# A change to a kernel

A Trainium2 kernel in raw Bass. Each change is traced through the code before it is run; then its result is given, and at the end why.

## The inputs

From the reference program:

~~~python
D_MODEL = 1024
BATCH = 1
SEQ = 512
DEPTH = 2
N_MEM = 256
EPS = 1e-6
HEAD_DIM = 128
RET_HEADS = D_MODEL // (2 * HEAD_DIM)
RET_DK = HEAD_DIM
RET_DV = HEAD_DIM
RET_CHUNK = 128
ROPE_BASE = 10000.0
HG_HEADS = D_MODEL // (2 * HEAD_DIM)
HG_DK = HEAD_DIM
HG_DV = HEAD_DIM
HG_CHUNK = 64
F_FLOOR = 1e-6
DSA_HEADS = D_MODEL // HEAD_DIM
DSA_HD = HEAD_DIM
DSA_BRANCHES = ((128, 1), (512, 4), (2048, 16))
DSA_BLOCK = 128
REL_BUCKETS = 32
REL_MAX_DIST = 2048
XA_HEADS = 4
XA_HD = D_MODEL // XA_HEADS
D_FF = ((8 * D_MODEL // 3 + 127) // 128) * 128
CONV_W = 3
N_EVEN = (DEPTH + 1) // 2
N_ODD = DEPTH // 2
EV_SIZES = (RET_HEADS * RET_DK, RET_HEADS * RET_DK, RET_HEADS * RET_DV, RET_HEADS * RET_DV,
            HG_HEADS * HG_DK, HG_HEADS * HG_DK, HG_HEADS * HG_DV, HG_HEADS * HG_DV)
EV_IN = sum(EV_SIZES)
EV_OUT = RET_HEADS * RET_DV + HG_HEADS * HG_DV
OD_IN = 3 * DSA_HEADS * DSA_HD
OD_OUT = DSA_HEADS * DSA_HD
HEAD_DIM_2 = 64
D_ATTN = D_MODEL // 2
def setup_inputs(seed=0):
    out = dict(first_inputs(seed))
    for name, value in second_inputs(seed + 1).items():
        if name != "x":
            out[name + "_2"] = value
    return out
def setup_inputs(seed=0):
    import zlib
    import numpy as np
    out = dict(_drawn_inputs(seed))
    spreads = {}
    factors = {'ev_ret_norm_g': 3.48,
     'ev_hg_norm_g': 3.3,
     'od_q_norm_g': 8.0,
     'od_k_norm_g': 8.0,
     'xa_norm_g': 8.0,
     'xa_mem_norm_g': 6.813,
     'xa_q_norm_g': 8.0,
     'xa_k_norm_g': 8.0,
     'ffn_conv_b': 4.454,
     'q_norm_g_2': 21.444,
     'k_norm_g_2': 8.0,
     'norm_ffn_g_2': 3.242,
     'pool_scale_2': 3.101}
    for name, (base, spread) in spreads.items():
        noise = np.random.default_rng([zlib.crc32(name.encode()), seed]).standard_normal(out[name].shape)
        drawn = base * np.exp(spread * noise) if base else spread * noise
        out[name] = jnp.asarray(drawn.astype(out[name].dtype))
    for name, factor in factors.items():
        out[name] = (out[name] * factor).astype(out[name].dtype)
    return out
~~~

## The kernel

This version passes the check below. Parts that the changes do not touch are left out, as marked.

~~~python
import contextlib
import math
import numpy as np
import concourse.bass as bass
from concourse import mybir
F32 = mybir.dt.float32
F32R = mybir.dt.float32r
I32 = mybir.dt.int32
ALU = mybir.AluOpType
ACT = mybir.ActivationFunctionType
AX = mybir.AxisListType
P = 128
S = 512
M = 256
D = 1024
KT = D // P
ST = S // P
# ... lines 18 to 21 left out
UNIT = 2048
P1 = {}
for _name, _n in (("mix", KT), ("xa", KT), ("mem", KT), ("xq", 2), ("xk", 2), ("ffn", KT),
                  ("cw", 3 * FT), ("cb", FT)):
    P1[_name] = (sum(n for _, n in P1.values()), _n)
P1_N = sum(n for _, n in P1.values())
PX = {}
for _name, _n in (("ret", 4), ("hg", 4), ("lb", 12), ("oq", 1), ("ok", 1)):
    PX[_name] = (sum(n for _, n in PX.values()), _n)
PX_N = sum(n for _, n in PX.values())
P2 = {}
for _name, _n in (("mix", KT), ("q", 1), ("k", 1), ("cw", 6), ("ps", KT), ("ffn", KT)):
# ... lines 34 to 40 stand in the diff
LAG = 3
PV_LAG = 5
HG_CHUNK = 64
E_W = 640
CHAIN_2, CHAIN_P = 111, 12
def tables():
    t = np.arange(S, dtype=np.float32)
    half = P // 2
    inv = (1.0 / (np.float32(10000.0) ** (np.arange(half, dtype=np.float32) / half))).astype(np.float32)
    ang = (t[None, :] * inv[:, None]).astype(np.float32).astype(np.float64)
    cos, sin = np.cos(ang), np.sin(ang)
    rot = np.stack([np.concatenate([cos, cos]), np.concatenate([sin, -sin])], 1)
    j = np.arange(P)[:, None]
# ... lines 54 to 84 left out
        self.base, self.off = 0, 0
# ... lines 86 to 94 left out
class Counts:
    def __init__(self, eng, chain_sem=None):
        self.eng, self.sem = eng, chain_sem
        self.job = Pos()
        self.unit = Pos()
# ... lines 100 to 107 left out
        self.row = Pos()
# ... lines 109 to 117 left out
    def link(self, ins):
        ins.then_inc(self.sem, 1)
# ... lines 120 to 123 left out
        before = {k: (pos.base, pos.off) for k, pos in self.all.items()}
# ... lines 125 to 129 left out
        for k, (base, off) in before.items():
# ... lines 131 to 134 left out
def program(nc, a, out, scratch):
    ctx = contextlib.ExitStack()
    with ctx:
        WS_T = 44
        base = (nc.sbuf_base + 31) // 32 * 32
        ws = ctx.enter_context(nc.sbuf_tensor("ws", [P, WS_T, S], F32))
        assert nc.sbuf_base - base == WS_T * S * 4
        wsr = nc.alloc_sbuf_tensor_at("wsr", [P, WS_T, S], F32R, offset=base)
        def sb(name, shape, dt=F32):
            return ctx.enter_context(nc.sbuf_tensor(name, shape, dt))
        def sem(name):
            return ctx.enter_context(nc.semaphore(name))
# ... lines 147 to 179 left out
        G = ctx.enter_context(nc.psum_tensor("G", [P, 4, S], F32))
        psS = ctx.enter_context(nc.psum_tensor("psS", [P, 2, S], F32))
        psT = ctx.enter_context(nc.psum_tensor("psT", [P, 2, S], F32))
# ... lines 183 to 187 left out
        MEMT, MH, ML, KX, MV, XQ, XP, XPT = 0, 4, 8, 12, 16, 20, 28, 32
        XOL, XOH = 0, 36
        OQ, OK, OV, OE, OP, OPT = 0, 8, 16, 24, 32, 36
        FQ, FK, FV, FP, CDEC, FNC, FPT, CX, CB, CC, PX_, PINV, PL = 0, 4, 8, 12, 42, 16, 24, 32, 34, 36, 38, 40, 42
# ... lines 192 to 206 left out
        ov = flat(OV, 8).rearrange("p (t c) -> p t c", c=D)
# ... lines 208 to 217 left out
        job_done, job_free, piece_done = sem("job_done"), sem("job_free"), sem("piece_done")
        act_read = sem("act_read")
# ... lines 220 to 225 left out
        s_done, mx_ready, p_exp, p_ready = sem("s_done"), sem("mx_ready"), sem("p_exp"), sem("p_ready")
# ... lines 227 to 263 left out
        def _(sp):
            for m in range(4):
                sp.dma_start(x[:, 2 * m:2 * m + 2, :], a["x"][:, 2 * m:2 * m + 2, :]).then_inc(x_in[m], 16)
            sp.dma_start(raw[:, 0, :], a["units"][0]).then_inc(raw_in[0], 16)
            for dst, s_ in ((par1[:], a["par1"]), (parx[:], a["parx"]), (par2[:], a["par2"]), (fb[:], a["fb"]),
                            (causal[:], a["causal"]), (hmask[:], a["hg_masks"])):
                sp.dma_start(dst, s_).then_inc(par_in, 16)
            sp.dma_start(raw[:, 1, :], a["units"][1]).then_inc(raw_in[1], 16)
            with sp.Fori(1, (N_UNITS + 2) // 2) as i:
                for j in range(2):
                    sp.wait_ge(wl_ready, i * 2 + (j - 1))
                    sp.dma_start(raw[:, j, :], a["units"][i * 2 + j]).then_inc(raw_in[j], 16)
            for m in range(4):
                sp.wait_ge(job_free, JOBS_ALL - 1 + m)
# ... lines 278 to 280 left out
        def _(pe):
            c = Counts(pe)
            def take_unit():
                pe.wait_ge(wl_ready, c.unit.v + 1)
            def take_job():
                pe.wait_ge(job_free, c.job.v + 1)
            def end_job(mm):
                mm.then_inc(job_done, 1)
                c.job.off += 1
            def passes(o, w0, w1, op, k, cols, first, last, swap=False):
                u = c.unit.p
                for n, (w, h) in enumerate(((wH, op[0]), (wH, op[1]), (wL, op[0]))):
                    wt, mv = w[:, u, w0:w1], h[:, k, cols]
                    mm = pe.matmul(o, mv if swap else wt, wt if swap else mv,
                                   start=first and n == 0, stop=last and n == 2)
                return mm
# ... lines 297 to 385 left out
            def first_jobs(spread_out=True):
                def first(k):
                    pe.wait_ge(rl_ready, c.rw.v + k + 1)
                    if k == KT - 1:
                        total()
                def second(k):
                    if k == 2 and spread_out:
                        spread()
# ... lines 394 to 406 stand in the diff
                        wait(pe, pt_ready, c.row.v + (r - 1))
                        for kt in range(nk(r)):
                            mm = pe.transpose(psT[:, r % 2, kt * P:kt * P + P], probs(r)[:, kt * P:kt * P + P],
                                              ident[:])
                        mm.then_inc(t_done, 1)
# ... lines 412 to 422 stand in the diff
            pd_op = (wsr[:, PX_:PX_ + 2, :], wsr[:, PL:PL + 2, :])
            cv_op = (wsr[:, CC:CC + 2, :], wsr[:, CB:CB + 2, :])
            xo_op = (wsr[:, XOH:XOH + KT, :], wsr[:, XOL:XOL + KT, :])
            mg_op = (wsr[:, MGH:MGH + KT, :], wsr[:, MGL:MGL + KT, :])
            at_op = (wsr[:, FQ:FQ + 4, :], wsr[:, FK:FK + 4, :])
            def ffn():
                first_jobs()
                with c.repeat(FT // 2 - 1, job=2, unit=2):
                    plain(h_op)
                    plain(h_op)
# ... lines 433 to 453 left out
            for l in range(2):
                if l == 0:
# ... lines 456 to 463 left out
                    pe.wait_ge(job_free, c.job.v + 2)
                    for s_ in range(18):
                        if s_ < 16:
                            h, jb = s_ // 4, s_ % 4
                            wait(pe, rp_ready, s_ - 1)
# ... lines 469 to 480 left out
                    pe.wait_ge(job_free, c.job.v + 2)
# ... lines 482 to 537 left out
                else:
                    for j in range(12):
                        if j == 0:
                            first_jobs(False)
                        elif 1 < j < 8:
                            plain(h_op)
                        elif j >= 8:
                            token_major(h_op)
# ... lines 546 to 548 left out
                            spread()
                            spread()
                    def score(r):
# ... lines 552 to 560 stand in the diff
                    pe.wait_ge(job_free, c.job.v + 2)
                    residual(h_op, mem=True)
                pe.wait_ge(nl_ready, c.nrm.v + 8)
                c.nrm.off += 8
                for j in range(8):
# ... lines 566 to 569 left out
                    if 1 <= j <= 4:
                        stats("pair", j - 1, ntt=2)
                for j in range(4):
                    plain(h_op, operand=normed if j == 0 else None)
                    spread(w=M)
                    if j:
                        stats("pair", j - 1)
                c.nrm.off += 8
                stats("pair", 3)
                def score(r):
                    h, qt = r // ST, r % ST
                    for t in range(2):
# ... lines 582 to 591 stand in the diff
                attention(16, lambda r: 2, lambda r: ws[:, XP + r % 4, 0:M], score, pv, 1, p_exp)
                pe.wait_ge(job_free, c.job.v + 2)
# ... lines 594 to 600 stand in the diff
                        token_major(h_op)
                    elif j > 1:
# ... lines 603 to 616 stand in the diff
                        take_job()
                    mm = pe.matmul(G[:, c.job.p * 2 + h % 2, :], ident[0:8, h:h + 1].to_broadcast([8, P]),
                                   ws[0:8, CDEC, :], start=True, stop=True)
                    if h % 2 == 1:
                        end_job(mm)
                def score(r):
                    h, qt = r // ST, r % ST
                    lo = 64 * (h % 2)
# ... lines 625 to 647 stand in the diff
                take_unit()
                for jj in range(4):
                    take_job()
                    end_job(two_tiles(cv_op, range(2), ncol=D, a0=2 * jj))
                c.unit.off += 1
                for n in range(4):
                    plain(h_op)
                for jj in range(4):
                    if jj % 2 == 0:
                        take_unit()
                    take_job()
                    end_job(two_tiles(at_op, range(4), ncol=512, a0=2 * (jj % 2)))
# ... lines 660 to 669 left out
        def _(act):
            c = Counts(act, act_chain)
            activation = nc.scalar.activation
            def split(done=job_done, count=None):
                g = c.unit
                act.wait_ge(raw_in[g.p], (g.base + (g.off - g.p)) * 8 + 16)
                if count is not None:
                    act.wait_ge(done, count)
                activation(wH[:, g.p, :], raw[:, g.p, :], ACT.Copy).then_inc(wh_ready, 1)
                g.off += 1
            def step(read=None, unit=True):
                act.wait_ge(job_done, c.job.v + 1)
                g = G[:, c.job.p * 2:c.job.p * 2 + 2, :]
                if read:
                    read(g)
                c.job.off += 1
                if unit:
                    split(job_done, c.job.v)
# ... lines 688 to 702 left out
            def residual(pieces=False, mem=None, gain=None):
# ... lines 704 to 708 left out
                for jj in range(4):
                    if pieces:
                        for n in range(2):
                            act.wait_ge(piece_done, c.piece.v + 1)
                            c.piece.off += 1
                            split(piece_done, c.piece.v)
                    c.job.off += 1
                    act.wait_ge(job_free, c.job.v + 2)
                    if gain:
                        for k in (2 * jj, 2 * jj + 1):
                            activation(hH[:, k, :], x[:, k, :], ACT.Identity, scale=gain(k)).then_inc(rh_ready, 1)
                            c.rw.off += 1
                    square(x[:, 2 * jj:2 * jj + 2, :])
# ... lines 722 to 728 stand in the diff
                    step(store(out_h(n_out), ACT.Copy), unit=False)
                    n_out += 1
                for s_ in range(rows + LAG):
                    if s_ < rows:
                        act.wait_ge(mx_ready, c.row.v + (s_ + 1))
                        exp(s_).then_inc(p_exp, 1)
                    r = s_ - LAG
# ... lines 736 to 743 stand in the diff
                out()
                c.row.off += rows
                c.lay.off += 1
            def exp_plain(r, p_):
                return activation(p_, p_, ACT.Exp, bias=mxt[:, r % 4:r % 4 + 1], accum_out=den[:, r % 4:r % 4 + 1])
            def copy_rows(pt, n):
                def copy(r):
                    h, qt = r // ST, r % ST
                    k = n(r)
                    return activation(pt[:, h % 2, 0:k, qt * P:qt * P + P],
                                      psT[:, r % 2, 0:k * P].rearrange("p (k q) -> p k q", q=P), ACT.Copy)
                return copy
            def ffn(l, gain):
                def pair_step(i):
                    act.wait_ge(job_free, c.job.v + 3)
                    if l is not None:
                        for t in range(2):
                            ins = activation(sq[:, 0, t, :], tn[:, t, :], ACT.Identity,
                                             bias=par1[:, l, bass.ds(i * 2 + (P1["cb"][0] + t), 1)],
                                             scale=par1[:, l, bass.ds(i * 2 + (P1["cw"][0] + 2 * FT + t), 1)])
                        ins.then_inc(act_y, 1)
# ... lines 765 to 800 left out
            for l in range(2):
                if l == 0:
# ... lines 803 to 839 left out
                    for m in range(2):
                        c.job.off += 1
                        act.wait_ge(job_free, c.job.v + 2)
                        square(ws[:, OS2 + 2 * m:OS2 + 2 * m + 2, :])
                    heads(h_tiles[4:8])
                else:
# ... lines 846 to 854 left out
                    probs = lambda r: ws[:, OP + r % 4, 0:(r % ST + 1) * P]
# ... lines 856 to 864 left out
                def exp(r):
                    return activation(xprobs(r), psS[:, r % 2, 0:M], ACT.Exp, bias=mxt[:, r % 4:r % 4 + 1],
                                      scale=rsq[:, r:r + 1], accum_out=den[:, r % 4:r % 4 + 1])
                attention(16, None, xprobs, exp, copy_rows(xpt, lambda r: 2),
                          lambda m: wsr[:, XOH + 2 * m:XOH + 2 * m + 2, :], 1)
                residual(gain=lambda k: col1(l, "ffn", k))
                ffn(l, (lambda k: col1(1, "mix", k)) if l == 0 else (lambda k: col2("mix", k)))
# ... lines 872 to 884 stand in the diff
                def pool_heads():
                    act.wait_ge(pd_ready, c.lay.v - 2)
# ... lines 887 to 895 stand in the diff
                            act.wait_ge(job_free, c.job.v + 3)
                            store(ws[:, GATE + 2 * jj:GATE + 2 * jj + 2, :], ACT.Sigmoid)(
                                ws[:, GATE + 2 * jj:GATE + 2 * jj + 2, :])
# ... lines 899 to 901 left out
                activation(wsr[:, CC:CC + 2, :], ws[:, CX:CX + 2, :], ACT.Copy).then_inc(cvh_ready, 1)
                gates()
                for jj in range(4):
                    step(unit=jj == 3)
# ... lines 906 to 916 left out
        def _(dve):
            c = Counts(dve, dve_chain)
            V = nc.vector
            def split():
                g = c.unit
                dve.wait_ge(wh_ready, g.v + 1)
                V.tensor_tensor(wL[:, g.p, :], raw[:, g.p, :], wH[:, g.p, :].bitcast(F32), ALU.subtract)\
                    .then_inc(wl_ready, 1)
                g.off += 1
            def step(read=None, unit=True, act_too=False):
                dve.wait_ge(job_done, c.job.v + 1)
                if act_too:
                    dve.wait_ge(act_read, c.ar.v + 1)
                    c.ar.off += 1
                g = G[:, c.job.p * 2:c.job.p * 2 + 2, :]
                if read:
                    read(g)
                else:
                    dve.wait_ge(job_free, c.job.v + 2)
                    V.memset(tick[:], 0.0).then_inc(job_free, 1)
                c.job.off += 1
                if unit:
                    split()
            def store(dst, form=lambda g: g, mul=None):
                def read(g):
                    if mul is None:
                        V.tensor_copy(dst, form(g)).then_inc(job_free, 1)
                    else:
                        V.tensor_scalar(dst, form(g), mul, None, ALU.mult).then_inc(job_free, 1)
                return read
            quarters = lambda g: g.rearrange("p a (b c) -> p (a b) c", c=256)
            def squared(m, read):
                def both(g):
# ... lines 950 to 973 left out
            def rstd_raw(pairs, dst, dup, count):
                n = 32 // (4 * dup)
                rows = lambda t: t[:, 0:32].rearrange("p (n c) -> p n c", n=n)
# ... lines 977 to 987 left out
            def tokens(dst, dup):
                def read(g):
                    for tt in range(ST):
                        ins = V.tensor_scalar(dst[:, tt, :], quarters(g)[:, tt, :], rbc[:, tt * dup:tt * dup + 1],
                                              None, ALU.mult)
                    ins.then_inc(job_free, 1)
                return read
            def scaled(dst):
                def read(g):
                    V.tensor_tensor(dst, g, rb_pair, ALU.mult).then_inc(job_free, 1)
                return read
            def diagonal(cols):
                wait(dve, rb_ready, c.bc.v - 1)
                for tt, col in enumerate(cols):
                    ins = V.tensor_scalar(diag[:, c.bc.p, tt * P:tt * P + P], ident[:], rsb[:, col:col + 1], None, ALU.mult)
                ins.then_inc(diag_ready, 1)
                c.bc.off += 1
# ... lines 1005 to 1016 left out
            def residual(pieces=False, mem=None, gain=None):
                for jj in range(4):
# ... lines 1019 to 1021 left out
                    def add(g):
                        V.tensor_tensor(x[:, 2 * jj:2 * jj + 2, :], x[:, 2 * jj:2 * jj + 2, :], g, ALU.add)\
                            .then_inc(job_free, 1)
# ... lines 1025 to 1031 left out
                    if mem is not None and jj == 0:
                        split()
                        rstd(4, 2, D)
                        diagonal(range(2))
                    else:
                        fold(jj)
# ... lines 1038 to 1044 stand in the diff
                    def tail(g):
                        V.tensor_tensor(out_l(n_out), g, out_h(n_out).bitcast(F32), ALU.subtract).then_inc(job_free, 1)
                    step(tail, unit=False, act_too=True)
                    n_out += 1
                for s_ in range(rows + 2):
                    if s_ < rows:
                        dve.wait_ge(s_done, c.row.v + (s_ + 1))
                        row(s_)
                    r = s_ - 1
                    if 0 <= r < rows:
# ... lines 1055 to 1060 stand in the diff
                out()
                c.row.off += rows
                c.lay.off += 1
            def row_max(r, src):
                return V.tensor_reduce(mxt[:, r % 4:r % 4 + 1], src, AX.X, ALU.max, negate=True)
            def ffn(l, gain, before=None):
                def pair_step(i):
                    step(scaled(tn[:]), unit=False)
                    if l is not None:
                        dve.wait_ge(act_y, c.hd.v + 1)
                        for tap, lag in ((1, 1), (0, 2)):
                            for t in range(2):
                                w = par1[:, l, bass.ds(i * 2 + (P1["cw"][0] + tap * FT + t), 1)]
                                ins = V.scalar_tensor_tensor(sq[:, 0, t, lag:S], tn[:, t, 0:S - lag], w,
# ... lines 1075 to 1077 left out
                        ins.then_inc(taps_ready, 1)
# ... lines 1079 to 1082 left out
                    dve.wait_ge(job_free, c.job.v + 2)
# ... lines 1084 to 1089 left out
                dve.wait_ge(job_free, c.job.v + 2)
# ... lines 1091 to 1101 left out
            dve.sem_inc(job_free, 2)
# ... lines 1103 to 1108 left out
            def bias_rows():
                def whole(g):
                    V.tensor_copy(bb[:, 0:2, 0:S], g[0:8]).then_inc(job_free, 1)
                def rest(g):
                    V.tensor_copy(bb[:, 2, 0:S], g[0:8, 0, :])
                    V.tensor_copy(bb[:, :, S:E_W], g[0:8, 1, 0:3 * P].rearrange("p (b w) -> p b w", b=3))\
                        .then_inc(job_free, 1)
                step(whole, unit=False)
                step(rest, unit=False)
                dve.wait_ge(job_free, c.job.v + 2)
# ... lines 1119 to 1156 left out
            for l in range(2):
                if l == 0:
                    dve.wait_ge(table_in, 32)
                    dve.wait_ge(nl_ready, c.nrm.v)
                    def rotary(dst):
                        def read(g):
# ... lines 1163 to 1165 left out
                            ins = V.tensor_tensor(tn[p1], g[p0], rot_s[p0].unsqueeze(1).to_broadcast([64, 2, S]), ALU.mult)
                            ins.then_inc(job_free, 1)
                            dve.wait_ge(job_free, c.job.v + 3)
                            c.link(V.tensor_tensor(dst, dst, tn[:], ALU.add))
                        return read
                    def forget(jj):
                        def read(g):
                            f2, k2 = ws[:, CUM + 2 * jj:CUM + 2 * jj + 2, :], ws[:, KEY + 2 * jj:KEY + 2 * jj + 2, :]
                            for t in range(2):
                                h = 2 * jj + t
                                ins = V.tensor_scalar(f2[:, t, :], f2[:, t, :], oml[:, h:h + 1], lb[:, h:h + 1],
                                                      ALU.mult, ALU.add)
                            ins.then_inc(job_free, 1)
                            dve.wait_ge(job_free, c.job.v + 3)
# ... lines 1180 to 1201 left out
                    dve.wait_ge(job_free, c.job.v + 2)
                    V.memset(tick[:], 0.0).then_inc(ln_in, 1)
                    n_out = 0
                    for s_ in range(17):
                        if s_ < 16:
                            h, jb = s_ // 4, s_ % 4
                            w = S - jb * P
                            dve.wait_ge(rs_done, s_ + 1)
# ... lines 1210 to 1234 left out
                    for h in range(4):
                        ins = V.tensor_tensor_scan(ws[:, CUM + h, :], ws[:, RST, :], ws[:, CUM + h, :], 0.0,
                                                   ALU.mult, ALU.add)
                    ins.then_inc(scan_ready, 1)
# ... lines 1239 to 1242 left out
                    def mask(lev):
                        for h in range(4):
# ... lines 1245 to 1248 left out
                            if lev == 0:
                                ins = V.tensor_tensor(d, b, hmask[:, 0:1, :].to_broadcast([P, 4, P]), ALU.mult)
                            elif lev < 6:
                                ins = V.copy_predicated(d, hmask[:, lev:lev + 1, :].bitcast(I32).to_broadcast([P, 4, P]), b)
                            elif lev == 6:
                                ins = V.tensor_copy(hsx1[:, h], b[:, 0:2, :])
                            else:
                                ins = V.tensor_copy(ws[:, SX2 + h, :], psS[:, n % 2, :])
                            ins.then_inc(hm_ready, 1)
                    for lev in range(8):
# ... lines 1259 to 1267 left out
                        if lev == 0:
                            V.tensor_tensor(flat(ZA, 4), flat(ZA, 4), key, ALU.mult)
                            ins = V.tensor_tensor(flat(ZB, 4), flat(ZB, 4), gq, ALU.mult)
                        else:
                            z0, z1 = blocks(z, half)
                            V.tensor_tensor(z0, z0, blocks(key, half)[0], ALU.mult)
                            ins = V.tensor_tensor(z1, z1, blocks(gq, half)[1], ALU.mult)
                        ins.then_inc(hz_ready, 1)
# ... lines 1276 to 1281 left out
                else:
                    rstd(4, ST, D)
                    by_token(1)
                    for j in range(12):
# ... lines 1286 to 1296 left out
                        if 5 <= j <= 8:
                            dve.wait_ge(rb_ready, c.bc.v)
                            for h in (2 * j - 10, 2 * j - 9):
                                ins = V.tensor_tensor(ws[:, OK + h, :], ws[:, OK + h, :], psT[:, (first + h) % 2, :], ALU.mult)
# ... lines 1301 to 1303 left out
                            else:
                                ins.then_inc(keys_ready, 1)
                                rstd_raw(4, rsq, 1, P)
                    dve.wait_ge(keys_ready, 1)
                    dve.wait_ge(job_free, c.job.v + 2)
                    V.memset(tick[:], 0.0).then_inc(kv_ready, 1)
                    dve.wait_ge(e_in, 16)
                    probs = lambda r: ws[:, OP + r % 4, 0:(r % ST + 1) * P]
                    def row(r):
                        h, qt = r // ST, r % ST
                        c.link(V.scalar_tensor_tensor(probs(r), psS[:, r % 2, 0:(qt + 1) * P], rsq[:, r:r + 1],
                                                      ws[:, OE + h, (3 - qt) * P:S], ALU.mult, ALU.add))
                        row_max(r, probs(r)).then_inc(mx_ready, 1)
# ... lines 1317 to 1328 left out
                for j in range(4):
                    if j < 3:
                        diagonal((2 * j + 2, 2 * j + 3))
                    def queries(g):
                        for t in range(2):
                            ins = V.tensor_scalar(ws[:, XQ + 2 * j + t, :], g[:, t, :],
                                                  gqk[:, 1 + 2 * l + t:2 + 2 * l + t], None, ALU.mult)
                        ins.then_inc(job_free, 1)
                    step(squared(j, queries))
                    dve.wait_ge(rb_ready, c.bc.v - (1 if j < 3 else 0))
                    ins = V.tensor_tensor(kx[:, 2 * j:2 * j + 2, :], kx[:, 2 * j:2 * j + 2, :],
                                          psT[:, (first + j) % 2, 0:M].unsqueeze(1).to_broadcast([P, 2, M]), ALU.mult)
                ins.then_inc(kv_ready, 1)
                rstd(4, 16, 256)
                xprobs = lambda r: ws[:, XP + r % 4, 0:M]
                def row(r):
                    c.link(row_max(r, psS[:, r % 2, 0:M]))
                    V.tensor_tensor(mxt[:, r % 4:r % 4 + 1], mxt[:, r % 4:r % 4 + 1], rsq[:, r:r + 1], ALU.mult)\
                        .then_inc(mx_ready, 1)
                attention(16, xprobs, row, lambda m: wsr[:, XOH + 2 * m:XOH + 2 * m + 2, :],
                          lambda m: wsr[:, XOL + 2 * m:XOL + 2 * m + 2, :], 1)
# ... lines 1350 to 1353 left out
                    ffn(1, lambda k: col2("mix", k), lambda: second_gains(par2[:, 0:1, :], fb[:, 0:1]))
            with c.repeat(2, chain=CHAIN_2, **LAYER) as l:
                rstd(4, ST, D)
# ... lines 1357 to 1363 stand in the diff
                        if j == 2:
                            rstd_raw(2, rsb, 2, 64)
                            diagonal(k_cols(0))
                            diagonal(k_cols(1))
                        step(squared(j - 2, store(ws[:, FQ + 2 * (j - 2):FQ + 2 * (j - 2) + 2, :], mul=gqk[:, 5:6])))
# ... lines 1369 to 1385 stand in the diff
                dve.wait_ge(f_done, c.lay.v - 2)
                V.tensor_tensor(ft(3), psT[0:8, 1, :], rbt[0:8, :], ALU.mult).then_inc(f_raw, 1)
                dve.wait_ge(f_act, c.lay.v - 2)
                c.link(V.tensor_scalar(ft(3), ft(3), fbc[:, 0:1], 0.0, ALU.add, ALU.min))
# ... lines 1390 to 1395 stand in the diff
                dve.wait_ge(keys_ready, c.lay.v - 1)
                V.memset(tick[:], 0.0).then_inc(kv_ready, 1)
                probs = lambda r: ws[:, FP + r % 4, 0:(r % ST + 1) * P]
                def row(r):
                    h, qt = r // ST, r % ST
                    n = (qt + 1) * P
                    col = ((h // 2) * 4 + qt) * 2 + h % 2
                    c.link(V.scalar_tensor_tensor(probs(r), psS[:, r % 2, 0:n], rsq[:, col:col + 1],
                                                  ws[:, FNC + h, 0:n], ALU.mult, ALU.add))
# ... lines 1405 to 1418 stand in the diff
                    for t in range(2):
                        w = col2("cw", tap * 2 + t)
                        if lag == 0:
                            ins = V.tensor_scalar(y[:, t, :], z[:, t, :], w, None, ALU.mult)
                        else:
                            ins = V.scalar_tensor_tensor(y[:, t, lag:S], z[:, t, 0:S - lag], w, y[:, t, lag:S],
                                                         ALU.mult, ALU.add)
                    c.link(ins)
                V.tensor_tensor(y, y, ws[:, CB:CB + 2, :], ALU.mult).then_inc(cv_ready, 1)
                def gates():
                    for jj in range(4):
                        step(scaled(ws[:, GATE + 2 * jj:GATE + 2 * jj + 2, :]))
                        yield jj
                for jj in gates():
                    dve.wait_ge(act_read, c.ar.v + 1)
                    c.ar.off += 1
                    dve.wait_ge(job_free, c.job.v + 2)
# ... lines 1436 to 1442 left out
                def branch(unit):
                    for jj in range(4):
                        def gated(g):
# ... lines 1446 to 1448 left out
                            V.tensor_tensor(sq[:, c.mg.p], ws[:, GATE + 2 * jj:GATE + 2 * jj + 2, :], g, ALU.mult)\
                                .then_inc(job_free, 1)
# ... lines 1451 to 1461 left out
        def _(pool):
# ... lines 1463 to 1518 left out
            for l in range(2):
# ... lines 1520 to 1534 left out
                rstd(rsb, ST)
                ffn()
                if l == 0:
                    rstd(rsb, ST)
            c.job.off = sum(JOBS_1)
            c.lay.off = 3
            c.sq.off, c.bc.off, c.row.off, c.piece.off = 0, 0, 0, 0
            with c.repeat(2, chain=CHAIN_P, job=JOBS_2, stat=4, hd=FT // 2, lay=1, mg=8, mh=4):
# ... lines 1543 to 1549 stand in the diff
                for src, dst, lag in ((u, pa, 1), (pa, pb, 2), (pb[:, 1:2, :], pa[:, 1:2, :], 4),
                                      (pa[:, 1:2, :], pb[:, 1:2, :], 8)):
                    n = src.shape[1]
                    c.link(W.tensor_tensor(dst[:, :, 0:lag], src[:, :, 0:lag],
# ... lines 1554 to 1556 left out
                for d, s_ in ((pa, slice(0, 64)), (pb, slice(64, P))):
                    c.link(W.tensor_tensor(d[s_], d[s_], inv[s_], ALU.mult))
                c.link(W.tensor_tensor(pa[0:64], pa[0:64], u[0:64], ALU.subtract))
                W.tensor_tensor(pb[64:P], pb[64:P], u[64:P], ALU.subtract).then_inc(pd_ready, 1)
                pool.wait_ge(pdh_ready, c.lay.v - 2)
                c.link(W.tensor_tensor(wsr[0:64, PL:PL + 2, :], pa[0:64], wsr[0:64, PX_:PX_ + 2, :].bitcast(F32),
                                       ALU.subtract))
# ... lines 1564 to 1570 stand in the diff
                        o = ws[:, MG + 2 * jj:MG + 2 * jj + 2, :]
                        W.tensor_tensor(o, o, sq[:, c.mg.p], ALU.add).then_inc(mg_ready, 1)
                        c.mg.off += 1
                        c.job.off += 1
                        if last:
                            pool.wait_ge(mgh_ready, c.mh.v + 1)
                            W.tensor_tensor(wsr[:, MGL + 2 * jj:MGL + 2 * jj + 2, :], o,
                                            wsr[:, MGH + 2 * jj:MGH + 2 * jj + 2, :].bitcast(F32), ALU.subtract).then_inc(mgl_ready, 1)
# ... lines 1579 to 1592 left out
def _units(w, width=256):
    return [_unit(w, 0, w.shape[0] // P, c, c + width) for c in range(0, w.shape[1], width)]
def _out_units(w):
    return [_unit(w, k0, k1, c, c + 256) for c in range(0, D, 256) for k0, k1 in ((0, 8), (8, 16), (16, 22))]
def _in_units(w):
    half = w.shape[1] // 2
    return [u for c in range(0, half, 256) for u in (_unit(w, 0, KT, c, c + 256), _unit(w, 0, KT, half + c, half + c + 256))]
def kernel(**inputs):
    import concourse.bacc as bacc
    from concourse.bass_utils import run_bass_kernel_spmd as run
    i = {k: np.asarray(v) for k, v in inputs.items()}
    units = []
    for l in range(2):
        od = i["od_w_in"][0]
        units += _units(i["ev_w_in"][0]) if l == 0 else _units(od[:, D:2 * D]) + _units(od[:, 0:D]) + _units(od[:, 2 * D:])
        units += _units(i["ev_w_out"][0] if l == 0 else i["od_w_out"][0])
        units += _units(i["xa_w_kv"][l]) + _units(i["xa_w_q"][l]) + _units(i["xa_w_o"][l])
# ... lines 1610 to 1621 stand in the diff
        units += _units(gates[:, 0:D]) + _units(i["w_attn_out_2"][l], 512)
        units += _units(i["w_o_2"][l]) + _in_units(i["w_ffn_in_2"][l]) + _out_units(i["w_ffn_out_2"][l])
    assert len(units) == N_UNITS
    units += [np.zeros((P, UNIT), np.float32)] * 2
    par1 = np.stack([np.concatenate(
# ... lines 1627 to 1629 left out
    parx = np.concatenate([_columns(i["ev_ret_norm_g"][0]), _columns(i["ev_hg_norm_g"][0]),
                           _columns(i["hg_lb_logits"]), _columns(i["od_q_norm_g"][0]), _columns(i["od_k_norm_g"][0])], 1)
    twice = lambda v: np.concatenate([v, v])
    par2 = np.stack([np.concatenate(
# ... lines 1634 to 1649 left out
~~~

## The check

Each version is built for the chip and then run in the instruction-level simulator with its race detector on. The run must end, and the outputs must be finite and agree with the reference within bounds. A version can fail by a data race, a semaphore race, a deadlock, NaN or inf, wrong values, a read of memory that it has not written, or a refusal by the build. The simulator fills memory that was never written with NaN and refuses most reads of bytes that still belong to an earlier tile. The race detector takes semaphore waits and drains, with what follows from them, as order. Queue order serves between TensorE's matmuls and transposes, except in the row-tile case below; on another engine it does not order a compute instruction's write after an earlier compute instruction's read, whatever the distance. It also counts as data races, when nothing orders them, two engines on one PSUM bank and 32-partition quadrant, reads included; two matmuls from different row tiles of one tiling mode into one bank and quadrant; and two Pool instructions in which different Q7 cores both read or both write the same 16 partitions, the cores being counted from each operand's start partition. A wait on an engine's compute instruction covers its earlier compute instructions. Most reads of SBUF or PSUM bytes last written under another tensor's name are refused, padding included.

## Change 1, to the kernel above

~~~diff
--- before.py
+++ after.py
@@ -34,7 +34,7 @@
     P2[_name] = (sum(n for _, n in P2.values()), _n)
 P2_N = sum(n for _, n in P2.values())
 UNITS_1 = (70, 66)
-UNITS_2 = 64
+UNITS_2 = 66
 N_UNITS = sum(UNITS_1) + 2 * UNITS_2
 JOBS_1 = (72, 66)
 JOBS_2 = 70
@@ -394,13 +394,37 @@
                 plain(h_op, operand=first)
                 c.rw.off += 8
                 plain(h_op, operand=second)
-            def attention(rows, nk, probs, score, pv, per_job, scores_read):
+            def attention(rows, nk, probs, score, pv, per_job, scores_read, fill=(), starts=(), values=False):
                 pe.wait_ge(kv_ready, c.lay.v + 1)
                 pe.wait_ge(ms_ready, c.stat.v)
+                j0, per_rows = c.job.off, ST * per_job
+                def take(off):
+                    pe.wait_ge(job_free, c.job.base + (off + 1))
+                    return off % 2
+                fill_off = lambda n: j0 + 2 * n
+                head_off = lambda n: j0 + n + min(n + 1, len(fill))
+                def step_of(n):
+                    for k in range(KT):
+                        if k == 0:
+                            take_unit()
+                            take(fill_off(n))
+                        mm = fill[n](k, fill_off(n) % 2)
+                        if k == KT - 1:
+                            mm.then_inc(job_done, 1)
+                            c.unit.off += 1
+                        yield
+                running = []
                 for s_ in range(rows + PV_LAG):
                     if s_ < rows:
                         wait(pe, scores_read, c.row.v + (s_ - 1))
                         score(s_).then_inc(s_done, 1)
+                    if s_ in starts:
+                        running.append(step_of(starts.index(s_)))
+                    if running:
+                        for _ in running[0]:
+                            break
+                        else:
+                            running.pop()
                     r = s_ - LAG
                     if 0 <= r < rows:
                         pe.wait_ge(p_ready, c.row.v + (r + 1))
@@ -412,11 +436,14 @@
                     r = s_ - PV_LAG
                     if r >= 0:
                         pe.wait_ge(pt_ready, c.row.v + (r + 1))
-                        if r % (ST * per_job) == 0:
-                            take_job()
-                        mm = pv(r // ST, r % ST)
-                        if r % (ST * per_job) == ST * per_job - 1:
-                            end_job(mm)
+                        if r % per_rows == 0:
+                            pair = take(head_off(r // per_rows))
+                            if values and r:
+                                pe.wait_ge(job_free, c.job.base + (fill_off(r // per_rows - 1) + 3))
+                        mm = pv(r // ST, r % ST, pair)
+                        if r % per_rows == per_rows - 1:
+                            mm.then_inc(job_done, 1)
+                c.job.off += rows // per_rows + len(fill)
                 c.row.off += rows
                 c.lay.off += 1
             h_op, m_op, a_op = (hH, hL), (mH, mL), (aH, aL)
@@ -552,9 +579,9 @@
                         h, qt = r // ST, r % ST
                         return pe.matmul(psS[:, r % 2, 0:(qt + 1) * P], ws[:, OQ + h, qt * P:qt * P + P],
                                          ws[:, OK + h, 0:(qt + 1) * P], start=True, stop=True)
-                    def pv(h, qt):
+                    def pv(h, qt, pair):
                         for kt in range(qt + 1):
-                            mm = pe.matmul(G[:, c.job.p * 2 + h % 2, qt * P:qt * P + P], ov[:, kt, h * P:h * P + P],
+                            mm = pe.matmul(G[:, pair * 2 + h % 2, qt * P:qt * P + P], ov[:, kt, h * P:h * P + P],
                                            opt[:, h % 2, kt, qt * P:qt * P + P], start=(kt == 0), stop=(kt == qt))
                         return mm
                     attention(32, lambda r: r % ST + 1, lambda r: ws[:, OP + r % 4, :], score, pv, 2, mx_ready)
@@ -582,10 +609,10 @@
                         mm = pe.matmul(psS[:, r % 2, 0:M], ws[:, XQ + 2 * h + t, qt * P:qt * P + P],
                                        kx[:, 2 * h + t, :], start=(t == 0), stop=(t == 1))
                     return mm
-                def pv(h, qt):
+                def pv(h, qt, pair):
                     for t in range(2):
                         for kt in range(2):
-                            mm = pe.matmul(G[:, c.job.p * 2 + t, qt * P:qt * P + P],
+                            mm = pe.matmul(G[:, pair * 2 + t, qt * P:qt * P + P],
                                            xv[:, kt, h * 256 + t * P:h * 256 + t * P + P],
                                            xpt[:, h % 2, kt, qt * P:qt * P + P], start=(kt == 0), stop=(kt == 1))
                     return mm
@@ -594,7 +621,7 @@
                 residual(xo_op, late=True)
                 ffn()
             with c.repeat(2, **LAYER):
-                for j in range(10):
+                for j in range(7):
                     if j == 0:
                         first_jobs()
                     elif j in (4, 5):
@@ -603,14 +630,15 @@
                         plain(h_op)
                     if 1 <= j <= 4:
                         stats("half", (j - 1) % 2, npairs=2)
-                    if 5 <= j <= 8:
+                    if 3 <= j <= 6:
                         for b in range(2):
                             spread(lo=64 * b, hi=64 * b + 64, bank=j % 2)
                 take_unit()
-                pe.wait_ge(job_free, c.job.v + 1)
+                pe.wait_ge(job_free, c.job.v + 2)
                 for k in range(KT):
                     mm = passes(psT[:, 1, :], k * P, k * P + P, h_op, k, slice(0, S), k == 0, k == KT - 1)
                 mm.then_inc(f_done, 1)
+                c.unit.off += 1
                 pe.wait_ge(c_ready, c.lay.v - 2)
                 for h in range(8):
                     if h % 2 == 0:
@@ -625,23 +653,30 @@
                     return pe.matmul(psS[:, r % 2, 0:(qt + 1) * P],
                                      ws[lo:lo + 64, FQ + h // 2, qt * P:qt * P + P],
                                      ws[lo:lo + 64, FK + h // 2, 0:(qt + 1) * P], start=True, stop=True)
-                def pv(h, qt):
+                def pv(h, qt, pair):
                     lo = 64 * (h % 2)
                     for kt in range(qt + 1):
-                        mm = pe.matmul(G[lo:lo + 64, c.job.p * 2 + (h // 2) % 2, qt * P:qt * P + P],
+                        mm = pe.matmul(G[lo:lo + 64, pair * 2 + (h // 2) % 2, qt * P:qt * P + P],
                                        ws[:, FV + kt, h * 64:h * 64 + 64], fpt[:, h % 2, kt, qt * P:qt * P + P],
                                        start=(kt == 0), stop=(kt == qt))
                     return mm
-                attention(32, lambda r: r % ST + 1, lambda r: ws[:, FP + r % 4, :], score, pv, 4, mx_ready)
+                def conv_input(k, pair):
+                    for t in range(2):
+                        mm = passes(G[:, pair * 2 + t, :], k * 256 + t * P, k * 256 + t * P + P, h_op, k, slice(0, S),
+                                    k == 0, k == KT - 1)
+                    return mm
+                attention(32, lambda r: r % ST + 1, lambda r: ws[:, FP + r % 4, :], score, pv, 4, mx_ready,
+                          fill=[conv_input] * 3, starts=(1, 14, 29))
                 pe.wait_ge(pdl_ready, c.lay.v - 3)
+                take_unit()
                 for jj in range(4):
                     take_job()
                     for t in range(2):
                         o = 2 * jj + t
-                        mm = passes(G[:, c.job.p * 2 + t, :], (KT + o) * P, (KT + o + 1) * P, pd_op, o // 4,
+                        mm = passes(G[:, c.job.p * 2 + t, :], o * P, o * P + P, pd_op, o // 4,
                                     slice(0, S), True, True)
                     end_job(mm)
-                c.unit.off += 1
+                c.unit.off += 2
                 for n in range(8):
                     plain(h_op)
                 pe.wait_ge(cvl_ready, c.lay.v - 3)
@@ -722,7 +757,7 @@
                     split(job_done, c.job.v)
                     if mem is not None and jj == 1:
                         heads([mH[:, k, :] for k in range(KT)], M)
-            def attention(rows, nk, probs, exp, copy, out_h, per_job, between=None):
+            def attention(rows, nk, probs, exp, copy, out_h, per_job, between={}):
                 n_out = 0
                 def out():
                     nonlocal n_out
@@ -736,8 +771,8 @@
                     if r >= 0:
                         act.wait_ge(t_done, c.row.v + (r + 1))
                         copy(r).then_inc(pt_ready, 1)
-                    if between and s_ == rows - LAG:
-                        between()
+                    if s_ in between:
+                        between[s_]()
                     h = (s_ - PV_LAG) // ST - 1
                     if (s_ - PV_LAG) % ST == 0 and h >= 0 and h % per_job == per_job - 1:
                         out()
@@ -872,13 +907,14 @@
             with c.repeat(2, chain=2, **LAYER):
                 act.dma_start(ws[:, PINV:PINV + 2, :], a["pool_inv"].rearrange("p (a b) -> p a b", b=S))\
                     .then_inc(pinv_in, 16)
-                for j in range(10):
+                for j in range(7):
                     step(square if j < 4 else None)
                 act.wait_ge(f_raw, c.lay.v - 2)
                 ft = lambda n: ws[0:8, FNC + n, :]
                 c.link(activation(ft(0), ft(3), ACT.Abs, bias=fbc[:, 0:1]))
                 c.link(activation(ft(1), ft(0), ACT.Exp, scale=-1.0))
                 activation(ft(2), ft(1), ACT.Ln, bias=1.0).then_inc(f_act, 1)
+                split()
                 for n in range(4):
                     step(unit=False)
                 probs = lambda r: ws[:, FP + r % 4, 0:(r % ST + 1) * P]
@@ -887,9 +923,12 @@
                     activation(wsr[0:64, PX_:PX_ + 2, :], sq[0:64, 0], ACT.Copy)
                     activation(wsr[64:P, PX_:PX_ + 2, :], sq[64:P, 1], ACT.Copy).then_inc(pdh_ready, 1)
                 attention(32, None, probs, lambda r: exp_plain(r, probs(r)), copy_rows(fpt, lambda r: r % ST + 1),
-                          lambda m: wsr[:, FQ + 2 * m:FQ + 2 * m + 2, :], 4, pool_heads)
+                          lambda m: wsr[:, FQ + 2 * m:FQ + 2 * m + 2, :], 4,
+                          {12: step, 24: step, 29: pool_heads})
+                step()
                 for jj in range(4):
                     step(unit=jj == 3)
+                split()
                 def gates():
                     for jj in range(4):
                         def read(_):
@@ -1038,7 +1077,7 @@
                         split()
                     if mem is not None and jj == 1:
                         norm(lambda k: memt[:, k, :], lambda k: col1(mem, "mem", k), M)
-            def attention(rows, probs, row, out_h, out_l, per_job):
+            def attention(rows, probs, row, out_h, out_l, per_job, between={}):
                 n_out = 0
                 def out():
                     nonlocal n_out
@@ -1055,6 +1094,8 @@
                         dve.wait_ge(p_exp, c.row.v + (r + 1))
                         c.link(V.reciprocal(rden[:, r % 4:r % 4 + 1], den[:, r % 4:r % 4 + 1]))
                         V.tensor_scalar(probs(r), probs(r), rden[:, r % 4:r % 4 + 1], None, ALU.mult).then_inc(p_ready, 1)
+                    if s_ in between:
+                        between[s_]()
                     h = (s_ - PV_LAG) // ST - 1
                     if (s_ - PV_LAG) % ST == 0 and h >= 0 and h % per_job == per_job - 1:
                         out()
@@ -1357,7 +1398,7 @@
                 by_token(2)
                 diagonal(range(ST))
                 k_cols = lambda b: [((b // 2) * 4 + tt) * 2 + b % 2 for tt in range(4)]
-                for j in range(10):
+                for j in range(7):
                     if j < 2:
                         step(squared(j, store(ws[:, FK + 2 * j:FK + 2 * j + 2, :])))
                     elif j < 4:
@@ -1369,17 +1410,17 @@
                     elif j < 6:
                         step(tokens(ws[:, FV:FV + 4, (j - 4) * 256:(j - 4) * 256 + 256], 2))
                     else:
-                        step(scaled(ws[:, CX + 2 * (j - 6):CX + 2 * (j - 6) + 2, :]))
+                        step(scaled(ws[:, PX_:PX_ + 2, :]))
                     if j == 1:
                         spread_rms()
                     if j == 5:
                         rstd_raw(2, rsq, 2, 64)
-                    if 5 <= j <= 8:
+                    if 3 <= j <= 6:
                         dve.wait_ge(rb_ready, c.bc.v)
-                        ins = V.tensor_tensor(ws[:, FK + j - 5, :], ws[:, FK + j - 5, :], psT[:, j % 2, :], ALU.mult)
-                        if j < 8:
-                            diagonal(k_cols(2 * j - 8))
-                            diagonal(k_cols(2 * j - 7))
+                        ins = V.tensor_tensor(ws[:, FK + j - 3, :], ws[:, FK + j - 3, :], psT[:, j % 2, :], ALU.mult)
+                        if j < 6:
+                            diagonal(k_cols(2 * j - 4))
+                            diagonal(k_cols(2 * j - 3))
                         else:
                             ins.then_inc(keys_ready, 1)
                 ft = lambda n: ws[0:8, FNC + n, :]
@@ -1390,6 +1431,7 @@
                 c.link(V.tensor_tensor(ft(3), ft(3), ft(2), ALU.subtract))
                 V.tensor_tensor_scan(ws[0:8, CDEC, :], ones[0:8, 0:1].to_broadcast([8, S]), ft(3), 0.0,
                                      ALU.mult, ALU.add).then_inc(c_ready, 1)
+                split()
                 for m in range(4):
                     step(store(ws[:, FNC + 2 * m:FNC + 2 * m + 2, :], mul=-1.0), unit=False)
                 dve.wait_ge(job_free, c.job.v + 2)
@@ -1405,14 +1447,19 @@
                     own = ws[:, FP + r % 4, qt * P:n]
                     c.link(V.tensor_tensor(own, own, causal[:], ALU.add))
                     row_max(r, probs(r)).then_inc(mx_ready, 1)
+                def conv_input(n):
+                    step(scaled(ws[:, CX + 2 * n:CX + 2 * n + 2, :]))
                 attention(32, probs, row, lambda m: wsr[:, FQ + 2 * m:FQ + 2 * m + 2, :],
-                          lambda m: wsr[:, FK + 2 * m:FK + 2 * m + 2, :], 4)
+                          lambda m: wsr[:, FK + 2 * m:FK + 2 * m + 2, :], 4,
+                          {12: lambda: conv_input(0), 24: lambda: conv_input(1)})
+                conv_input(2)
                 for jj in range(4):
                     def pools(g):
                         for t in range(2):
                             ins = V.tensor_scalar(ws[:, MG + 2 * jj + t, :], g[:, t, :], col2("ps", 2 * jj + t), None, ALU.mult)
                         ins.then_inc(job_free, 1)
                     step(pools, unit=jj == 3)
+                split()
                 z, y = ws[:, CC:CC + 2, :], ws[:, CX:CX + 2, :]
                 c.link(V.tensor_tensor(z, z, y, ALU.mult))
                 for tap, lag in ((2, 0), (1, 1), (0, 2)):
@@ -1543,7 +1590,7 @@
                 rstd(rsb, ST)
                 rstd(rsb, 32)
                 rstd(rsq, 32)
-                pool.wait_ge(job_free, c.job.v + 12)
+                pool.wait_ge(job_free, c.job.v + 9)
                 pool.wait_ge(kv_ready, c.lay.v + 1)
                 pool.wait_ge(pinv_in, (c.lay.v - 2) * 16)
                 u, pa, pb = ws[:, PX_:PX_ + 2, :], sq[:, 0], sq[:, 1]
@@ -1564,7 +1611,7 @@
                 W.tensor_tensor(wsr[64:P, PL:PL + 2, :], pb[64:P], wsr[64:P, PX_:PX_ + 2, :].bitcast(F32), ALU.subtract)\
                     .then_inc(pdl_ready, 1)
                 c.lay.off += 1
-                c.job.off += 10 + 4 + 2 + 4 + 8
+                c.job.off += 7 + 4 + 5 + 4 + 8
                 def merge(last):
                     for jj in range(4):
                         pool.wait_ge(job_free, c.job.v + 3)
@@ -1610,12 +1657,12 @@
         units += _in_units(i["ffn_w_in"][l]) + _out_units(i["ffn_w_out"][l])
     for l in range(2):
         w = i["w_in_2"][l]
-        units += _units(w[:, 512:1024]) + _units(w[:, 0:512]) + _units(w[:, 1024:1536]) + _units(w[:, 1544:2568])
-        both = np.zeros((P, UNIT), np.float32)
-        both[:, 0:D].reshape(P, KT, P)[:, :, 0:8] = w[:, 1536:1544].reshape(KT, P, 8).transpose(1, 0, 2)
+        units += _units(w[:, 512:1024]) + _units(w[:, 0:512]) + _units(w[:, 1024:1536]) + _units(w[:, 2312:2568])
+        forget, pools = np.zeros((P, UNIT), np.float32), np.zeros((P, UNIT), np.float32)
+        forget[:, 0:D].reshape(P, KT, P)[:, :, 0:8] = w[:, 1536:1544].reshape(KT, P, 8).transpose(1, 0, 2)
         for g in range(4):
-            both[64 * (g % 2):64 * (g % 2) + 64, D + 256 * g:D + 256 * g + 256] = i["pool_w_2"][l, g]
-        units.append(both)
+            pools[64 * (g % 2):64 * (g % 2) + 64, 256 * g:256 * g + 256] = i["pool_w_2"][l, g]
+        units += [forget] + _units(w[:, 1544:2312]) + [pools, np.zeros((P, UNIT), np.float32)]
         gates = w[:, 2568:]
         units += _units(gates[:, 2 * D:]) + _units(gates[:, D:2 * D])
         units += _units(i["w_conv_out_2"][l], D)
~~~

### Trace

**Step 1. The diff in order.**
- `UNITS_2` goes from 64 to 66; `JOBS_2` stays 70.
- PE `attention` gains `fill`, `starts`, `values`; explicit job offsets replace `take_job`/`end_job`. Touches G pairs, `job_free`, `job_done`, `c.unit`.
- The three `pv` functions take `pair`, the G pair to write.
- PE's second-kernel loop shrinks from 10 to 7; spreads move to j = 3..6; the psT wait becomes `+ 2`; the forget unit is consumed alone.
- PE runs three `conv_input` fills inside the attention; pools get their own unit, then `c.unit.off += 2`.
- ACT: `between` becomes a dictionary; bare `split()` after `f_act` and after pools; steps at 12 and 24, plus one after.
- DVE: the same shape, with `conv_input(n)` into `CX + 2n`; `PX_` is stored at j = 6.
- Pool: wait `+ 9`, and job total `7 + 4 + 5 + 4 + 8`.
- Host: units reordered, one zero unit appended.

**Step 2. Unit and job totals.** Units before attention output were 2+2+2+4+1 = 11. Now they are 2+2+2+1+1+3+1+1 = 13, which agrees with 66. Jobs were 10+4+2+4+8 = 28, and 7+4+5+4+8 = 28 keeps 70. ACT splits: 7, 1, 3, 1, 1 = 13. DVE's list is the same.

**Step 3. May the forget unit's slot be overwritten by the bare `split()`?** ACT reaches it after `act.wait_ge(f_raw, ...)`. DVE raises `f_raw` only after `dve.wait_ge(f_done, ...)`, and `f_done` sits on the last forget matmul. DVE's own split follows that same wait, so wL is covered too.

**Step 4. The zero unit.** Call conv units a, a+1, a+2, pools a+3, zero a+4. The bare split after pools writes a+6 over a+4, which PE never consumed. Can ACT overwrite wH while DVE still reads it for a+4? ACT waits `raw_in`; that load was issued after `sp.wait_ge(wl_ready, i * 2 + (j - 1))`, which for unit a+6 needs the DVE subtraction of a+4. Ordered. PE skips to a+5 through `c.unit.off += 2`.

**Step 5. psT under the moved spreads.** DVE reads bank j%2 at j = 3..6, after `step`. The forget matmul writes `psT[:, 1, :]`, last read by DVE at j = 5. The wait of `job_free >= v + 2`, with v seven jobs on, needs job 6 freed, and that increment follows the j = 5 read in DVE's program. A wait on an engine's compute instruction covers its earlier compute instructions, so this closes. FK rows 0 and 1 are stored at j = 0 and 1, before first use at j = 3.

**Step 6. `PX_` and CX.** The old j = 9 wrote `CX + 6` = 38 = `PX_`, from columns 2312:2568. The new j = 6 writes the same rows from the same columns. Pool waits for seven freed jobs, covering it. CX rows 32..37 get n = 0, 1, 2 before the convolution reads them.

**Step 7. Job numbering in the long attention.** j0 = 7 + 4 = 11 relative to the layer, per_rows = 16, two heads groups. `fill_off` gives j0, j0+2, j0+4; `head_off(0)` = j0+0+min(1,3) = j0+1, `head_off(1)` = j0+3. Fills use pair 1, heads use pair 0. ACT and DVE consume in order fill0 (s = 12), head0 ((s−5) = 16, s = 21), fill1 (s = 24), head1 (after the loop), fill2 (after that). That matches the numbering, provided PE raises `job_done` in the same order: one counter serves all of them.

**Step 8. In which order does PE raise `job_done`?** Each loop trip advances the generator one k, by `for _ in running[0]: break`.
- fill0: k = 0 at s = 1, k = 7 at s = 8. Popped at s = 9.
- head0: rows 0..15 at s = 5..20, increment at s = 20.
- fill1: k = 0 at s = 14, k = 7 at s = 21, after head0. Right order.
- head1: rows 16..31 at s = 21..36, increment on pv(31) at s = 36, the last trip of `range(37)`.
- fill2: k = 0 at s = 29, then 1..7 at s = 30..36. Its k = 7 also falls at s = 36.

Within one trip, `if running:` stands above the `r = s_ - PV_LAG` block. So at s = 36 the code emits fill2's k = 7 with `mm.then_inc(job_done, 1)`, then `pe.wait_ge(pt_ready, c.row.v + (r + 1))` for r = 31, then pv(31), then head1's `mm.then_inc(job_done, 1)`. Job j0+4 signals before job j0+3.

**Step 9. Does another wait protect head1's reader?** ACT, after copy(31), which raises `pt_ready`, calls `out()`: `step(store(...), unit=False)`. That waits `job_done >= c.job.v + 1`, with v = j0+3, hence j0+4. Fill0, head0, fill1 and fill2 already make j0+4. The wait is therefore met by fill2's last matmul, issued before pv(31). ACT's `step` then takes `G[:, c.job.p * 2:c.job.p * 2 + 2, :]`, pair 0, all 128 partitions.

pv(31) has h = 7, qt = 3, lo = 64: four matmuls into `G[64:128, 0 * 2 + 1, 384:512]`. It starts on the very `pt_ready` increment that ACT makes just before `out()`. No printed wait puts ACT's read after pv(31). The body of ACT's `store` is left out; the printed order rests on `step`.

TensorE completes matmuls in program order, but that only places fill2's increment before pv(31); it cannot help the reader.

**Step 10. What that access is.** The Trainium skill's PSUM page says TensorE writing while ScalarE reads the same bank and 32-partition quadrant is a collision, with no arbitration. Here the bytes overlap as well. DVE's `tail` waits `act_read` and the same early `job_done`, so it too reads beside the write. The two increments come from one engine in a fixed order, so it is no semaphore race in itself.

**Step 11. Remaining places.** Deadlock: head1's take at s = 21 needs head0 freed, which DVE does at its s = 21 after score(21), already issued by PE; ACT's part needs t_done 19, issued earlier in the same trip. Fill2's take at s = 29 needs fill1 freed at DVE s = 24. No cycle. `running.pop()` never sees two entries. With `fill=()`, `head_off(n)` = j0+n, so the other two attentions keep their jobs. `values` is false everywhere printed.

**Step 12. Weighing.** The counts, slots and moved buffers hold. The fault is the swapped `job_done` at s = 36: ACT's read of G pair 0 is unordered with pv(31) on every schedule, since no semaphore relates them. Wrong values could follow from the same place, but the race detector should report it first. The forecast is a data race on G in the last trip of the long attention.

Verdict before the run: it fails with a data race (chance of passing: 4 in 100).

### Result

The version failed with a data race.

~~~text
PsumBankConflict: PSUM bank conflict (core 0): Activation READ(G) and the earlier PE WRITE(G) both use PSUM bank 1, partitions 64-95, and nothing orders them: the earlier instruction is PE instruction #8574 and engine Activation is only synchronized with PE instructions through #8570.
Prior Instruction I-8075 :  PE Matmult out=[dt.float32@G_set+131968:[[2048, 64], [1, 128]]] in=[dt.float32@ws_set+16256:[[22528, 128], [1, 128]], dt.float32@ws_set+6080:[[22528, 128], [1, 64]]] start_tensor_calc=False stop_tensor_calc=True tile_size=(128, 64) tile_position=(0, 64)  update:S[job_done]++1
Current Instruction I-11489 : ACT Activation wait:S[job_done]>=R[Activation_tmp_11486] out=[dt.float32r@wsr_49_set+1024:[[22528, 128], [1, 1024]]] in=[dt.float32@G_set:[[2048, 128], [1, 1024]], 0, 1, 0] func=ActivationFunctionType.Copy  update:S[act_read]++1
~~~

## Trying a fix

Steps 8 and 9 found it. PE #8574 is the fourth matmul of `pv(31)`, carrying head1's `job_done`; #8570, four earlier, is fill2's last. Activation's READ(G) in bank 1, partitions 64-95, is `out()`. Advancing the fill after the PV block restores the job order.

~~~diff
--- before.py
+++ after.py
@@ -419,11 +419,4 @@
                         wait(pe, scores_read, c.row.v + (s_ - 1))
                         score(s_).then_inc(s_done, 1)
-                    if s_ in starts:
-                        running.append(step_of(starts.index(s_)))
-                    if running:
-                        for _ in running[0]:
-                            break
-                        else:
-                            running.pop()
                     r = s_ - LAG
                     if 0 <= r < rows:
@@ -444,4 +437,11 @@
                         if r % per_rows == per_rows - 1:
                             mm.then_inc(job_done, 1)
+                    if s_ in starts:
+                        running.append(step_of(starts.index(s_)))
+                    if running:
+                        for _ in running[0]:
+                            break
+                        else:
+                            running.pop()
                 c.job.off += rows // per_rows + len(fill)
                 c.row.off += rows
~~~

At s = 36 head1 now signals before fill2, so the reader's count covers `pv(31)`. The other completions stay fill0 at 8, head0 at 20, fill1 at 21. At s = 21 head1's take precedes fill1's last part, but it needs only head0 freed, so no cycle appears. Unit and job totals stay. A later fault in the pools or convolution, hidden until now, is the remaining risk. Chance of passing: 87 in 100.

The patched version passed the check.

With the fill block below the PV block head1's increment comes before fill2's at s = 36, and the pass bears out that this order removes the race; it was not run on a chip. The patch cures the fault and keeps all three fills. It gives up the fill part's place between the score and the waits on `p_ready` and `pt_ready` in every trip. Moving only the last trip's part would likely serve too.

## Why change 1 failed

The rule comes from the code: one `job_done` counter serves all jobs, and ACT and DVE read it as a count, so PE's increments must come in job order. Before the change `take_job` and `end_job` numbered jobs as they were issued, and no job was issued inside another. On a chip too, the PSUM page says, such an overlap is not arbitrated, raises an error and mostly returns wrong data.

The trace in hindsight. Step 8 decided it, and step 9 followed it to the reader's count. Two details are misstated, without effect on the verdict. Step 2's 11 and 13 units are those before the gate units, not before the attention output, since gate and convolution-output units stand between. Step 5 says that FK rows 0 and 1 are stored at j = 0 and 1, but `FK + 2 * j` stores rows 0 and 1 at j = 0 and rows 2 and 3 at j = 1; all four are stored before the first use at j = 3. These counts hold on a recount: 13 splits, 28 jobs, fills ending at s = 8, 21 and 36, heads at s = 20 and 36. The body of ACT's `store` was left out; the message confirms the read of the whole pair. The patched version keeps the unit order, the bare `split()` calls and the moved spreads, and it passes, so what steps 3 to 6 conclude stands as far as the simulator shows. The deadlock check in step 11 was made for the order before the patch, which no run carried to its end.

To carry over. When jobs that share one completion counter are interleaved in a software loop, list the trip and the place within the trip of every increment, the last trip included, and compare that order with the order in which the readers count.
